# A change to a kernel

A Trainium2 kernel in Tile for eight cores. Each change is traced through the code before it is run; then its result is given, and at the end why.

## The inputs

From the reference program:

~~~python
D_MODEL = 1024
BATCH = 1
SEQ = 2048
DEPTH = 1
GRID_W = 64
CTX_LEN = 256
CHUNK = 64
GLA_HEADS = 4
GLA_DK = 64
GLA_DV = 128
GLA_GATE_RANK = 16
GLA_GATE_TAU = 16.0
RET_HEADS = 4
RET_DK = 128
RET_DV = 128
RET_GAMMA_EXP0 = 5
ROPE_BASE = 10000.0
N_EXPERTS = 16
EC_CAPACITY_FACTOR = 2
EXPERT_FF = 1408
N_ADA = 6
EPS = 1e-6
GLA_QK = GLA_HEADS * GLA_DK
GLA_V = GLA_HEADS * GLA_DV
RET_QK = RET_HEADS * RET_DK
RET_V = RET_HEADS * RET_DV
MIX_WIDTH = GLA_V + RET_V
IN_WIDTHS = (GLA_QK, GLA_QK, GLA_V, 2 * GLA_GATE_RANK, GLA_V, RET_QK, RET_QK, RET_V, RET_V)
IN_WIDTH = sum(IN_WIDTHS)
IN_SPLIT_POINTS = tuple(int(p) for p in np.cumsum(IN_WIDTHS)[:-1])
kernel_name = 'hybrid_gla_retention_ec_moe_dit_block'
F32 = jnp.float32
_drawn_inputs = setup_float32
def setup_float32(seed: int = 0) -> dict:
    key = jax.random.key(0)
    ks = jax.random.split(key, 24)
    n = lambda k, shape, s: jax.random.normal(k, shape, F32) * s
    logit0 = jnp.asarray(np.log(2.0 ** (RET_GAMMA_EXP0 + np.arange(RET_HEADS)) - 1.0), F32)
    return {
        'x': n(ks[0], (BATCH, SEQ, D_MODEL), 1.0),
        'c': n(ks[1], (BATCH, D_MODEL), 1.0),
        'ctx': n(ks[2], (BATCH, CTX_LEN, D_MODEL), 1.0),
        'c_ctx': n(ks[3], (D_MODEL,), 1.0),
        'w_ada': n(ks[4], (DEPTH, D_MODEL, N_ADA * D_MODEL), 0.02),
        'b_ada': n(ks[5], (DEPTH, N_ADA * D_MODEL), 0.02),
        'norm1_w': 1.0 + n(ks[6], (DEPTH, D_MODEL), 0.02),
        'w_in': n(ks[7], (DEPTH, D_MODEL, IN_WIDTH), D_MODEL ** -0.5),
        'gla_gate_w': n(ks[8], (DEPTH, 2, GLA_GATE_RANK, GLA_QK), GLA_GATE_RANK ** -0.5),
        'gla_gate_b': n(ks[9], (DEPTH, 2, GLA_QK), 0.1),
        'ret_decay_logit': logit0[None, None, :] + n(ks[10], (DEPTH, 2, RET_HEADS), 0.05),
        'gla_norm_w': 1.0 + n(ks[11], (DEPTH, GLA_V), 0.02),
        'ret_norm_w': 1.0 + n(ks[12], (DEPTH, RET_V), 0.02),
        'w_out': n(ks[13], (DEPTH, MIX_WIDTH, D_MODEL), MIX_WIDTH ** -0.5),
        'norm2_w': 1.0 + n(ks[14], (DEPTH, D_MODEL), 0.02),
        'w_router': n(ks[15], (DEPTH, D_MODEL, N_EXPERTS), D_MODEL ** -0.5),
        'w_exp_gate': n(ks[16], (DEPTH, N_EXPERTS, D_MODEL, EXPERT_FF), D_MODEL ** -0.5),
        'w_exp_up': n(ks[17], (DEPTH, N_EXPERTS, D_MODEL, EXPERT_FF), D_MODEL ** -0.5),
        'w_exp_down': n(ks[18], (DEPTH, N_EXPERTS, EXPERT_FF, D_MODEL), EXPERT_FF ** -0.5),
        'final_norm_w': 1.0 + n(ks[19], (D_MODEL,), 0.02),
    }
def setup_float32(seed=0):
    import zlib
    import numpy as np
    out = dict(_drawn_inputs(seed))
    spreads = {}
    factors = {'norm1_w': 4.719,
     'gla_gate_b': 5.069,
     'gla_norm_w': 8.0,
     'ret_norm_w': 8.0,
     'norm2_w': 5.996,
     'final_norm_w': 2.841}
    for name, (base, spread) in spreads.items():
        noise = np.random.default_rng([zlib.crc32(name.encode()), seed]).standard_normal(out[name].shape)
        drawn = base * np.exp(spread * noise) if base else spread * noise
        out[name] = jnp.asarray(drawn.astype(out[name].dtype))
    for name, factor in factors.items():
        out[name] = (out[name] * factor).astype(out[name].dtype)
    return out
def setup_inputs():
    return {k: jnp.asarray(v).astype(jnp.bfloat16) for k, v in setup_float32(0).items()}
~~~

## The kernel

This version passes the check below. Parts that the changes do not touch are left out, as marked.

~~~python
from contextlib import ExitStack
from itertools import chain as chain_
import ml_dtypes
import numpy as np
import concourse.bass as bass
from concourse import mybir
from concourse.kernels.custom_comms import mesh
BF = mybir.dt.bfloat16
F32 = mybir.dt.float32
I32 = mybir.dt.int32
AF = mybir.ActivationFunctionType
OP = mybir.AluOpType
AX = mybir.AxisListType
G8 = [list(range(8))]
ALL = ("core_a", "core_b", "hbm")
EPS = 1e-6
GQ, GK, GV, GZ, GG, RQ, RK, RV, RG = 0, 256, 512, 1024, 1056, 1568, 2080, 2592, 3104
NF = 11
NK4 = 8
def input_shard_spec():
    return {
        "x": (None, ALL, None),
        "w_ada": (None, None, ALL),
        "b_ada": (None, ALL),
        "w_exp_gate": (None, ALL, None, None),
        "w_exp_up": (None, ALL, None, None),
        "w_exp_down": (None, ALL, None, None),
    }
BFN = ml_dtypes.bfloat16
PA, PP = {}, {}
def _pack(parts, where):
    cols, off = [], 0
    for name, a in parts:
        if a.dtype == np.int32:
            a = np.ascontiguousarray(a).view(np.uint16).view(BFN)
        else:
            a = a.astype(BFN)
        where[name] = (off, off + a.shape[1])
        cols.append(a)
        off += a.shape[1]
    return np.ascontiguousarray(np.concatenate(cols, axis=1))
def _tables():
    n = np.arange(256)
    t = {}
    p, q = np.arange(128)[:, None], np.arange(128)[None, :]
    rel = n[None, :].astype(np.float32) - n[:, None]
    rf = np.where(rel >= 0, rel, 1e30).astype(np.float32)
    rb = np.where(rel <= 0, -rel, 1e30).astype(np.float32)
    fold = lambda a: a.reshape(2, 128, 256).transpose(1, 0, 2).reshape(128, 512)
    ip = np.stack([n + 1, 256 - n]).astype(np.float32).reshape(1, 512)
    tok = np.arange(256).reshape(2, 128).T
    posk = np.stack([255 - tok, tok], axis=2).astype(np.float32).reshape(128, 4)
    t["A"] = _pack(
        [
            ("rel", np.concatenate([fold(rf), fold(rb)], axis=1)),
            ("ip", np.broadcast_to(ip, (128, 512))),
            ("dbl", 1.0 + np.eye(128)),
            ("mask", (p <= q).astype(np.int32)),
        ],
        PA,
    )
    info = np.zeros((128, 2, 16, 4), np.float32)
    info[..., 0] = np.arange(128)[:, None, None]
    info[..., 1] = np.arange(16)[None, None, :]
    r64 = np.ones((128, 64), np.float32)
    r64[:, ::16] = 0.0
    kt = np.zeros((6, 16), np.float32)
    for s in range(6):
        kt[s] = np.arange(16) * 2.0 ** (-4 * (s + 1))
    t["P"] = _pack(
        [
            ("lt", (p < q).astype(np.float32)),
            ("io256", np.broadcast_to(n[None, :], (128, 256))),
            ("info", info.reshape(128, 128)),
            ("r64", r64),
            ("ktab", np.broadcast_to(kt.reshape(1, 96), (128, 96))),
            ("posk", posk),
        ],
        PP,
    )
    m = np.zeros((2, 256, 256), np.float32)
    m[0] = n[:, None] > n[None, :]
    m[1] = n[:, None] < n[None, :]
    t["mctx"] = m.astype(BFN)
    t["posc"] = np.stack([255 - n, n]).astype(np.float32)
    ang_n = 32
    inv = (10000.0 ** (-np.arange(ang_n, dtype=np.float32) / ang_n)).astype(np.float32)
    pos = np.arange(2048)
    ang = np.concatenate([(pos // 64)[:, None] * inv, (pos % 64)[:, None] * inv], axis=1).astype(np.float32)
    s = np.float32(128.0 ** -0.5)
    t["cs"] = np.stack([np.cos(ang), np.sin(ang), np.cos(ang) * s, np.sin(ang) * s], axis=1).astype(np.float32)
    t["ident"] = np.eye(128).astype(BFN)
    le, gt = (p <= q) * 1.0, (p > q) * 1.0
    ge, lt_ = (p >= q) * 1.0, (p < q) * 1.0
    t["tri"] = np.stack([gt, lt_, le - 0.5, ge - 0.5, le, ge], axis=1).astype(np.float32)
    t["pid256"] = np.broadcast_to((np.arange(8) * 256.0)[:, None, None], (8, 128, 1)).astype(np.float32).copy()
    return t
def kernel(tc, ins, outs, dump=None):
    nc = tc.nc
    T = {k: nc.inline_tensor(v, name="tab_" + k) for k, v in _tables().items()}
    sync, act, dve, pool, pe = nc.sync, nc.scalar, nc.vector, nc.gpsimd, nc.tensor
    def bc(ap, shape):
        return ap.to_broadcast(shape)
    with ExitStack() as es:
        persist = es.enter_context(tc.sbuf_pool(name="persist", bufs=1))
        poolW = es.enter_context(tc.sbuf_pool(name="poolW", bufs=1))
        dramp = es.enter_context(tc.tile_pool(name="dramp", bufs=1, space=bass.MemoryType.DRAM))
        psR = es.enter_context(tc.psum_pool(name="psR", bufs=8))
        esA = ExitStack()
        poolA = esA.enter_context(tc.sbuf_pool(name="poolA", bufs=1))
        def rot(shape, dt=F32, name="rot"):
            return psR.tile(shape, dt, name=name, tag="rot")
        def quad(name):
            return [[rot([128, 512], F32, name) for _ in range(2)] for _ in range(2)]
        def k4t_(shape, dt, name):
            return poolA.tile(shape, dt, name=name, tag="kb4", bufs=NK4)
        act.preload_act_table_set("natural_log_exp_and_others")
        pid_s = sync.partition_id()
        dir_s, head_s = pid_s % 2, pid_s // 2
        pid_v = dve.partition_id()
        dir_v = pid_v % 2
        pid_a = act.partition_id()
        dir_a = pid_a % 2
        SYNC = mybir.DependencyInfo(mybir.DependencyClass.Sync, mybir.DependencyReason.DATA)
        chain = []
        def bulk(out, in_, window=3):
            d = sync.dma_start(out=out, in_=in_)
            if len(chain) >= window:
                tc.add_manual_dep(d.ins, chain[-window].ins.name, SYNC, reason="bounded queue of loads")
            chain.append(d)
            return d
        def after(d, ins):
            tc.add_manual_dep(d.ins, ins.ins.name, SYNC, reason="load behind the exchange")
        identt = persist.tile([128, 128], BF, name="ident")
        ident = identt[:]
        rows = poolA.tile([30, 128], BF, name="rows")
        rows2 = poolA.tile([16, 128], BF, name="rows2")
        r128 = lambda ap: ap.rearrange("(k p) -> k p", p=128)
        xt = persist.tile([128, 2, 1024], BF, name="xt")
        act.dma_start(out=rows[0:8, :], in_=r128(ins["c"][0, :]))
        sync.dma_start(out=ident, in_=T["ident"][:, :])
        act.dma_start(out=rows[8:16, :], in_=r128(ins["c_ctx"][:]))
        pool.dma_start(out=rows[16:22, :], in_=r128(ins["b_ada"][0, :]))
        pool.dma_start(out=rows[22:30, :], in_=r128(ins["norm1_w"][0, :]))
        bulk(xt[:], ins["x"][0].rearrange("(t p) d -> p t d", p=128))
        wada = poolW.tile([128, 8, 768], BF, name="wada", offset=57856)
        for k in range(0, 8, 4):
            bulk(wada[:, k : k + 4, :], ins["w_ada"][0, k * 128 : (k + 4) * 128, :].rearrange("(k p) n -> p k n", p=128))
        tabP = persist.tile([128, PP["posk"][1]], BF, name="tabP")
        bulk(tabP[:], T["P"][:, :])
        def tp_(name):
            a, b = PP[name]
            return tabP[:, a:b]
        lt, io256, info, r64, ktab, posk = [tp_(n) for n in ("lt", "io256", "info", "r64", "ktab", "posk")]
        lgl = poolA.tile([128, 9], BF, name="lgl")
        sync.dma_start(out=lgl[:, 0:8], in_=ins["ret_decay_logit"][:].rearrange("o d h -> o (d h)").partition_broadcast(128).rearrange("q o c -> q (o c)"))
        sync.dma_start(out=lgl[:, 8:9], in_=ins["ret_decay_logit"][0, bass.ds(dir_s, 1), bass.ds(head_s, 1)].partition_broadcast(128).rearrange("q o c -> q (o c)"))
        wgrp = {}
        off = 0
        for a, b in ((GV, GG), (GQ, GV), (RK, RV), (RV, RG), (RQ, RK), (GG, RQ), (RG, 3616)):
            wgrp[a] = (poolW.tile([128, 8, b - a], BF, name=f"win{a}", offset=off), a, b)
            off += 16 * (b - a)
        w_in3 = ins["w_in"][0].rearrange("(k p) n -> p k n", p=128)
        def load_cols(a, b):
            for k in range(0, 8, 4):
                bulk(wgrp[a][0][:, k : k + 4, :], w_in3[:, k : k + 4, a:b])
        gwz = poolA.tile([33, 2, 256], BF, name="gwz")
        pool.memset(gwz[:], 0.0)
        sync.dma_start(out=gwz[0:16, 0, :], in_=ins["gla_gate_w"][0, 0])
        sync.dma_start(out=gwz[16:32, 1, :], in_=ins["gla_gate_w"][0, 1])
        sync.dma_start(out=gwz[32:33, :, :], in_=ins["gla_gate_b"][0:1])
        load_cols(GV, GG)
        tri = poolA.tile([128, 6, 128], F32, name="tri")
        bulk(tri[:], T["tri"][:, :, :])
        load_cols(GQ, GV)
        load_cols(RK, RV)
        csr = poolA.tile([128, 2, 4, 64], F32, name="csr")
        bulk(csr[:], T["cs"][bass.ds(pid_s * 256, 256), :, :].rearrange("(t p) a f -> p t a f", p=128))
        load_cols(RV, RG)
        sync.dma_start(out=rows2[0:8, :], in_=r128(ins["norm2_w"][0, :]))
        sync.dma_start(out=rows2[8:12, :], in_=r128(ins["gla_norm_w"][0, :]))
        sync.dma_start(out=rows2[12:16, :], in_=r128(ins["ret_norm_w"][0, :]))
        ct = k4t_([128, 2, 1024], BF, "ct")
        bulk(ct[:], ins["ctx"][0].rearrange("(t p) d -> p t d", p=128))
        wctx = poolA.tile([128, 8, 464], BF, name="wctx")
        bulk(wctx[:, :, 448:464], w_in3[:, :, bass.ds(dir_s * 16 + GZ, 16)])
        for dst, base, n in ((0, GK, 64), (64, GV, 128), (192, RK, 128), (320, RV, 128)):
            bulk(wctx[:, :, dst : dst + n], w_in3[:, :, bass.ds(head_s * n + base, n)])
        gwc = poolA.tile([17, 64], BF, name="gwc")
        sync.dma_start(out=gwc[0:16, :], in_=ins["gla_gate_w"][0, bass.ds(dir_s, 1), :, bass.ds(head_s * 64, 64)].rearrange("o r c -> (o r) c"))
        sync.dma_start(out=gwc[16:17, :], in_=ins["gla_gate_b"][0, bass.ds(dir_s, 1), bass.ds(head_s * 64, 64)])
        mctx = poolA.tile([128, 2, 256], BF, name="mctx")
        sync.dma_start(out=mctx[:], in_=T["mctx"][bass.ds(dir_s, 1), :, :].rearrange("o (s p) t -> p (o s) t", p=128))
        posc = poolA.tile([128, 2], F32, name="posc")
        sync.dma_start(out=posc[:], in_=T["posc"][bass.ds(dir_s, 1), :].rearrange("o (t p) -> p (o t)", p=128), allow_slow_non_contiguous=True)
        load_cols(RQ, RK)
        tabA = poolA.tile([128, PA["mask"][1]], BF, name="tabA")
        bulk(tabA[:], T["A"][:, :])
        def ta_(name):
            a, b = PA[name]
            return tabA[:, a:b]
        rel, ip, dbl = [ta_(n) for n in ("rel", "ip", "dbl")]
        maskf = ta_("mask").bitcast(I32)
        load_cols(RG, 3616)
        load_cols(GG, RQ)
        wr = persist.tile([128, 8, 16], BF, name="wr")
        fnw = persist.tile([128, 1024], BF, name="fnw")
        pidf = persist.tile([128, 1], F32, name="pidf")
        def load_late():
            wout = poolW.tile([128, 8, 1024], BF, name="wout", offset=57856)
            bulk(wr[:], ins["w_router"][0].rearrange("(k p) e -> p k e", p=128))
            for k in range(0, 8, 2):
                bulk(wout[:, k : k + 2, :], ins["w_out"][0, k * 128 : (k + 2) * 128, :].rearrange("(k p) n -> p k n", p=128))
            bulk(fnw[:], ins["final_norm_w"][:].partition_broadcast(128))
            bulk(pidf[:], T["pid256"][bass.ds(pid_s, 1), :, :].rearrange("o p c -> (o p) c"))
            return wout
        ones = persist.tile([128, 128], BF, name="ones")
        pool.memset(ones[:], 1.0)
        zer = poolA.tile([128, 1], BF, name="zer")
        pool.memset(zer[:], 0.0)
        epst = persist.tile([128, 1], F32, name="epst")
        pool.memset(epst[:], EPS)
        def rstd(ap, scale=1.0, bias=0.0):
            act.activation(ap, ap, AF.Ln, scale=scale, bias=bias)
            act.activation(ap, ap, AF.Exp, scale=-0.5)
        onef = poolA.tile([128, 1], F32, name="onef")
        pool.memset(onef[:], 1.0)
        esM = ExitStack()
        esM.enter_context(tc.manual_schedule(engines={mybir.EngineType.PE, mybir.EngineType.Activation, mybir.EngineType.DVE}))
        cps = rot([128, 30], BF, "cps")
        pe.transpose(cps[:], rows[:], ident[0:30, 0:30])
        cols = persist.tile([128, 46], F32, name="cols")
        act.copy(cols[:, 0:30], cps[:])
        s16 = poolA.tile([128, 16], F32, name="s16")
        s16b = poolA.tile([128, 16], F32, name="s16b")
# ... lines 236 to 239 left out
        mv = poolA.tile([128, 8, 4], BF, name="mv")
# ... lines 241 to 243 left out
        def norm_a(src, name):
            ss = poolA.tile([128, 2], F32, name=name + "ss")
            xn = k4t_([128, 2, 1024], BF, name + "xn")
            for t in range(2):
                act.activation(xn[:, t, :], src[:, t, :], AF.Square, accum_out=ss[:, t : t + 1])
                rstd(ss[:, t : t + 1], 1.0 / 1024, epst[:])
            for t in range(2):
                dve.tensor_scalar_mul(xn[:, t, :], src[:, t, :], ss[:, t : t + 1])
            return xn
        def norm_b(xn):
            tps = []
            for kk in range(2):
                tp = rot([128, 4, 256], BF, "tp")
                tps.append(tp)
            for t in range(2):
                for k in range(8):
                    pe.transpose(tps[k // 4][:, k % 4, t * 128 : (t + 1) * 128], xn[:, t, k * 128 : (k + 1) * 128], ident)
            return tps
        def norm_c(tps, dstT, which, split):
            for K in range(8):
                src = tps[K // 4][:, K % 4, :]
                if split[K] == "a":
                    act.activation(dstT[:, K, :], src, AF.Identity, bias=mod[:, K, which : which + 1], scale=A1[:, K, which : which + 1])
                else:
                    dve.tensor_scalar(dstT[:, K, :], src, A1[:, K, which : which + 1], mod[:, K, which : which + 1], OP.mult, OP.add)
        xn = norm_a(xt, "nx")
# ... lines 270 to 274 left out
        modl = poolA.tile([128, 6, 2], F32, name="modl")
        modt = poolA.tile([128, 6, 2], F32, name="modt")
        dve.tensor_tensor(modt[:], aps[:, :, 2:4], bc(cols[:, 16:22].unsqueeze(2), [128, 6, 2]), OP.add)
        dve.tensor_tensor(modl[:], aps[:, :, 0:2], modt[:], OP.add)
        modall = poolA.tile([128, 8, 12], F32, name="modall")
        mesh.tile_mesh_allgather_device(tc, modall[:], modl[:].rearrange("p i s -> p (i s)"), "R p f -> S p R f", replica_groups=G8)
        wout = load_late()
        def log_sigmoid(dst, src, tmp):
            act.activation(tmp, src, AF.Abs)
            act.activation(tmp, tmp, AF.Exp, scale=-1.0)
            act.activation(tmp, tmp, AF.Ln, bias=1.0)
            dve.scalar_tensor_tensor(dst, src, 0.0, tmp, OP.min, OP.subtract)
        lg = poolA.tile([128, 9], F32, name="lg")
        lgt = poolA.tile([128, 9], F32, name="lgt")
        log_sigmoid(lg[:], lgl[:], lgt[:])
        deck = poolA.tile([128, 2, 2, 4], F32, name="deck")
# ... lines 291 to 295 left out
        A1 = poolA.tile([128, 8, 2], F32, name="A1")
# ... lines 297 to 301 left out
        def wcol(k, col, n):
            for t, a, b in wgrp.values():
                if a <= col < b:
                    return t[:, k, col - a : col - a + n]
        def proj(col, t):
            ps = rot([128, 512], F32, "pps")
            for k in range(8):
                pe.matmul(ps[:], hT[:, k, t * 128 : (t + 1) * 128], wcol(k, col, 512), start=(k == 0), stop=(k == 7))
            return ps
        def projT(col, m=128):
            ps = rot([128, 2, 256], F32, "ptp")
            for c in range(2 if m == 128 else 1):
                for k in range(8):
                    pe.matmul(ps[0:m, c, :], wcol(k, col + c * 128, m), hT[:, k, :], start=(k == 0), stop=(k == 7))
            return ps
        gv = poolA.tile([128, 2, 512], BF, name="gv")
        rv = poolA.tile([128, 2, 512], BF, name="rv")
        gzT = poolA.tile([33, 256], BF, name="gzT")
        pool.memset(gzT[:], 1.0)
        qk = poolA.tile([128, 2, 512], BF, name="qk_", tag="qk", bufs=1)
        kr = poolA.tile([128, 2, 512], BF, name="kr", tag="kr", bufs=1)
        q1, k2, q3 = [poolA.tile([128, 2, 2, 256], BF, name=n) for n in ("q1", "k2", "q3")]
        k4 = poolA.tile([128, 2, 2, 256], BF, name="k4_", tag="k4", bufs=1)
        Gd = poolA.tile([128, 8], F32, name="Gd")
# ... lines 326 to 329 left out
        def gla_pre(t):
            l = poolA.tile([128, 512], F32, name="la", tag="la", bufs=2)
            sp = poolA.tile([128, 512], F32, name="sp", tag="sp", bufs=2)
            ps = rot([128, 512], F32, "pre")
            pe.matmul(ps[:], gzT[:, t * 128 : (t + 1) * 128], gwz[:].rearrange("r d c -> r (d c)"), start=True, stop=True)
            act.activation(sp[:], ps[:], AF.Abs)
            act.activation(sp[:], sp[:], AF.Exp, scale=-1.0)
            act.activation(sp[:], sp[:], AF.Ln, bias=1.0)
            dve.scalar_tensor_tensor(l[:], ps[:], 0.0, sp[:], OP.min, OP.subtract)
            la.append(l)
        def gla_cum(t, kind):
            ps = rot([128, 512], F32, "cum")
            for d in range(2):
                pe.matmul(ps[:, d * 256 : (d + 1) * 256], tri[:, kind * 2 + d, :], la[t][:, d * 256 : (d + 1) * 256], start=True, stop=True)
            return ps
        def gla_exp(ps, sc):
            E = poolA.tile([128, 512], BF, name="E", tag="eb", bufs=4)
            act.activation(E[:], ps[:], AF.Exp, scale=sc)
            return E
        def gla_mul(eng, dst, t, lo, E):
            base = qk[:, t, lo : lo + 256].unsqueeze(1)
            eng.tensor_tensor(dst, bc(base, [128, 2, 256]), E[:].rearrange("p (d c) -> p d c", d=2), OP.mult)
        def gla_T(src, dst, eng):
            tp = rot([128, 8, 128], BF, "gtp")
            for t in range(2):
                for a in range(4):
                    pe.transpose(tp[:, a * 2 + t, :], src[t][:, a // 2, (a % 2) * 128 : (a % 2 + 1) * 128], ident)
            dv = dst[:].rearrange("p d c (t i) -> p (d c t) i", t=2)
            if eng is act:
                act.copy(dv, tp[:])
            else:
                dve.tensor_copy(dv, tp[:])
        def rope(ps, t, dst, ci):
            psv = ps[:].rearrange("p (h c f) -> p h c f", h=4, c=2)
            rt = k4t_([128, 2, 4, 2, 64], F32, "rt")
            t1, t2 = rt[:, 0], rt[:, 1]
            cosb = bc(csr[:, t, ci, :].unsqueeze(1).unsqueeze(1), [128, 4, 2, 64])
            sinb = bc(csr[:, t, ci + 1, :].unsqueeze(1).unsqueeze(1), [128, 4, 2, 64])
            dve.tensor_tensor(t1, psv, cosb, OP.mult)
            dve.tensor_tensor(t2, psv, sinb, OP.mult)
            dv = dst[:, t, :].rearrange("p (h c f) -> p h c f", h=4, c=2)
            pool.tensor_tensor(dv[:, :, 0, :], t1[:, :, 0, :], t2[:, :, 1, :], OP.subtract)
            pool.tensor_tensor(dv[:, :, 1, :], t2[:, :, 0, :], t1[:, :, 1, :], OP.add)
        def headT(src, dst):
            tp = rot([128, 4, 256], BF, "htp")
            for h in range(4):
                for t in range(2):
                    pe.transpose(tp[:, h, t * 128 : (t + 1) * 128], src[:, t, h * 128 : (h + 1) * 128], ident)
            act.copy(dst[:], tp[:])
# ... lines 379 to 382 left out
        def proj_k(t):
            ps = rot([128, 256], F32, "pk")
            for k in range(8):
                pe.matmul(ps[:], hT[:, k, t * 128 : (t + 1) * 128], wcol(k, GK, 256), start=(k == 0), stop=(k == 7))
            return ps
        pgk = [proj_k(t) for t in range(2)]
        prk = [proj(RK, 0)]
# ... lines 390 to 421 left out
        for a in range(4):
            d, c = a // 2, a % 2
            ps = rot([128, 2, 256], F32, "lg")
            for t in range(2):
                pe.matmul(ps[:, t, :], k4[:, t, d, c * 128 : (c + 1) * 128], gv[:, t, c * 256 : (c + 1) * 256], start=True, stop=True)
            first, second = (0, 1) if d == 0 else (1, 0)
            act.copy(Lf[:, a, :], ps[:, first, :])
            dve.scalar_tensor_tensor(
                blobg[:, c, :, d, 128:256],
# ... lines 431 to 443 left out
        for hp in range(2):
# ... lines 445 to 450 left out
            if hp:
                dve.tensor_copy(blob[:, hp * 4 : hp * 4 + 4, 0:128], ps[:])
            else:
                act.copy(blob[:, hp * 4 : hp * 4 + 4, 0:128], ps[:])
        if dump:
            dump("blob", blob)
        recv = k4t_([128, 8, 264], BF, "recv")
        mesh.tile_mesh_alltoall_device(tc, recv[:], blob[:], replica_groups=G8)
        hcT = k4t_([128, 8, 256], BF, "hcT")
        norm_c(ctp, hcT, 1, "vvvvaaaa")
        if dump:
            dump("hcT", hcT)
        decc = poolA.tile([128, 3], F32, name="decc")
# ... lines 464 to 466 left out
        gzc = poolA.tile([17, 256], BF, name="gzc")
# ... lines 468 to 472 left out
        kvc = poolA.tile([128, 2, 448], BF, name="kvc")
# ... lines 474 to 483 left out
        DT = poolA.tile([128, 4, 512], BF, name="DT")
        for h in range(4):
            e12 = poolA.tile([128, 2, 512], BF, name="e12", tag="sp", bufs=2)
# ... lines 487 to 494 left out
        cla = poolA.tile([128, 2, 64], F32, name="cla")
        clt = poolA.tile([128, 2, 64], F32, name="clt")
        log_sigmoid(cla[:], psg[:], clt[:])
        clh = poolA.tile([128, 2, 2, 64], BF, name="clh")
# ... lines 499 to 509 left out
        cw = poolA.tile([128, 2, 64], F32, name="cw")
        act.activation(cw[:], pse[:], AF.Exp, scale=1.0 / 16)
        kd2 = poolA.tile([128, 2, 2, 64], BF, name="kd2")
        kdr = poolA.tile([128, 2, 128], BF, name="kdr")
# ... lines 514 to 522 left out
        Sall = poolA.tile([128, 4, 256], F32, name="Sall")
# ... lines 524 to 526 left out
        Dg = poolA.tile([128, 8], F32, name="Dg")
# ... lines 528 to 539 left out
        rs = k4t_([128, 8, 256], BF, "rs")
        mesh.tile_mesh_alltoall_device(tc, rs[:], snd[:], replica_groups=G8)
        if dump:
            dump("rs", rs)
        tmp = {}
        for nm, src, sc, lo, eng in (("q1", pz, 1.0 / 16, 0, dve), ("k2", pz, -1.0 / 16, 256, pool), ("q3", pb, 1.0 / 16, 0, dve)):
            tmp[nm] = poolA.tile([128, 2, 2, 256], BF, name="t" + nm, tag="tq", bufs=3)
# ... lines 547 to 553 left out
        A2c = persist.tile([128, 8], F32, name="A2c")
        dve.scalar_tensor_tensor(A2c[:], mod[:, 32:40, 0], 1.0, cols[:, 30:38], OP.add, OP.mult)
        B2c = persist.tile([128, 8], F32, name="B2c")
        dve.tensor_copy(B2c[:], mod[:, 24:32, 0])
        rc = poolA.tile([128, 3, 8], F32, name="rc")
# ... lines 559 to 561 left out
        rch = poolA.tile([128, 2, 24], BF, name="rch")
# ... lines 563 to 565 left out
        g5b = persist.tile([128, 1024], F32, name="g5b")
        g2b = poolA.tile([128, 1024], BF, name="g2b", tag="sp", bufs=2)
        wrA = poolA.tile([128, 8, 2, 16], BF, name="wrA")
        wrf = poolA.tile([128, 8, 16], F32, name="wrf")
# ... lines 570 to 584 left out
        cB = poolA.tile([128, 16], F32, name="cB")
# ... lines 586 to 589 left out
        qr = poolA.tile([128, 2, 512], BF, name="qr", tag="kr", bufs=1)
# ... lines 591 to 593 left out
        decq = poolA.tile([128, 2, 4, 256], BF, name="decq")
# ... lines 595 to 597 left out
        krT = poolA.tile([128, 4, 256], BF, name="krT", tag="k4", bufs=1)
        headT(kr, krT)
        qrT = poolA.tile([128, 4, 256], BF, name="qrT", tag="qk", bufs=1)
        headT(qr, qrT)
        P = poolA.tile([128, 2, 2, 2, 128], BF, name="P", tag="tq", bufs=3)
# ... lines 603 to 615 left out
        PR = DT
# ... lines 617 to 634 left out
        def load_e(dst, src, nk, step=2):
            first = None
            for a in range(0, nk, step):
                b = min(nk, a + step)
                d = bulk(dst[:, a:b, :], src[a * 128 : b * 128, :].rearrange("(k p) f -> p k f", p=128))
                first = first or d
            return first
        wg[0] = poolW.tile([128, 8, 1408], BF, name="wg0", offset=0)
        load_e(wg[0], ins["w_exp_gate"][0, 0], 8)
        wu[0] = poolW.tile([128, 8, 1408], BF, name="wu0", offset=22528)
# ... lines 645 to 658 left out
        for t in range(2):
            for c in range(2):
                for q in range(2):
                    rows_ = slice(q * 64, (q + 1) * 64)
                    cols_ = slice(q * 128, (q + 1) * 128)
                    for d in range(2):
                        u = 4 * c + 2 * q + d
                        a = d * 2 + c
                        if t == d:
                            dve.tensor_copy(Sbd[rows_, d, c, t, cols_], rs[rows_, u, 128:256])
                        else:
                            dve.scalar_tensor_tensor(Sbd[rows_, d, c, t, cols_], rs[rows_, u, 128:256], Gd[rows_, a * 2 + d : a * 2 + d + 1], Lf[rows_, a, cols_], OP.mult, OP.add)
        for t in range(2):
# ... lines 672 to 679 left out
        x1 = persist.tile([128, 2, 1024], F32, name="x1")
        h2 = persist.tile([128, 2, 1024], BF, name="h2")
        h2d = dramp.tile([2048, 1024], BF, name="h2d")
        h2dv = h2d[:].rearrange("(r t p) d -> p r t d", r=8, p=128)
        st = poolA.tile([128, 2, 8], F32, name="st")
        mu = poolA.tile([128, 2, 4], F32, name="mu")
        mu2 = poolA.tile([128, 2, 4], F32, name="mu2")
        on = poolW.tile([128, 2, 1024], BF, name="on", offset=45056)
        oT = poolW.tile([128, 8, 256], BF, name="oT", offset=49152)
        ss2 = poolA.tile([128, 2, 2], F32, name="ss2")
        rs2 = poolA.tile([128, 2], F32, name="rs2")
        x1b = poolW.tile([128, 2, 1024], BF, name="x1b", offset=53248)
        h2T = k4t_([128, 8, 256], BF, "h2T")
        aff = poolA.tile([128, 2, 16], F32, name="aff")
        lo_ = poolA.tile([128, 2, 2, 16], F32, name="lo_")
        smx = poolA.tile([128, 2, 3], F32, name="smx")
        ov_ = lambda t, g: o[t][g][:].rearrange("p (h f) -> p h f", h=4)
        def hn_sq(t):
            sq = poolA.tile([128, 512], F32, name="sqr", tag="la", bufs=2)
            act.activation(sq[:], o[t][1][:], AF.Square)
            for h in range(4):
                act.activation(on[:, t, h * 128 : (h + 1) * 128], ov_(t, 0)[:, h, :], AF.Square, accum_out=st[:, t, h : h + 1])
            return sq
        def hn_stats(t, sq):
            dve.tensor_reduce(mu[:, t, :], ov_(t, 1), AX.X, OP.add)
            dve.tensor_scalar_mul(mu[:, t, :], mu[:, t, :], 1.0 / 128)
            dve.tensor_reduce(st[:, t, 4:8], sq[:].rearrange("p (h f) -> p h f", h=4), AX.X, OP.add)
            dve.tensor_scalar(st[:, t, :], st[:, t, :], 1.0 / 128, EPS, OP.mult, OP.add)
            dve.tensor_mul(mu2[:, t, :], mu[:, t, :], mu[:, t, :])
            dve.tensor_sub(st[:, t, 4:8], st[:, t, 4:8], mu2[:, t, :])
            rstd(st[:, t, :])
        def hn_apply(t):
            dve.scalar_tensor_tensor(mu2[:, t, :], mu[:, t, :], -1.0, st[:, t, 4:8], OP.mult, OP.mult)
            for h in range(4):
                act.activation(on[:, t, 512 + h * 128 : 512 + (h + 1) * 128], ov_(t, 1)[:, h, :], AF.Identity, bias=mu2[:, t, h : h + 1], scale=st[:, t, 4 + h : 5 + h])
            dve.tensor_tensor(on[:, t, 0:512].rearrange("p (h f) -> p h f", h=4), ov_(t, 0), bc(st[:, t, 0:4].unsqueeze(2), [128, 4, 128]), OP.mult)
            dve.tensor_mul(on[:, t, 0:512], on[:, t, 0:512], sg[:, t, 0:512])
            dve.tensor_mul(on[:, t, 512:1024], on[:, t, 512:1024], sg[:, t, 512:1024])
            tp = rot([128, 8, 128], BF, "otp")
            for k in range(8):
                pe.transpose(tp[:, k, :], on[:, t, k * 128 : (k + 1) * 128], ident)
            act.copy(oT[:, 0:4, t * 128 : (t + 1) * 128], tp[:, 0:4, :])
            dve.tensor_copy(oT[:, 4:8, t * 128 : (t + 1) * 128], tp[:, 4:8, :])
        def out_proj(t):
            pss = []
            for hf in range(2):
                ps = rot([128, 512], F32, "wo")
                pe.matmul(ps[:], ident, xt[:, t, hf * 512 : (hf + 1) * 512], start=True, stop=False)
                for k in range(8):
                    pe.matmul(ps[:], oT[:, k, t * 128 : (t + 1) * 128], wout[:, k, hf * 512 : (hf + 1) * 512], start=False, stop=(k == 7))
                pss.append(ps)
            return pss
        def x1_evac(t, pss):
            dve.tensor_copy(x1b[:, t, 0:512], pss[0][:])
# ... lines 734 to 740 left out
            for hf in range(2):
                sq = poolA.tile([128, 512], F32, name="sq2", tag="sp", bufs=2)
                act.activation(sq[:], pss[hf][:], AF.Square, accum_out=ss2[:, t, hf : hf + 1])
            dve.tensor_copy(h2T[:, 0:4, t * 128 : (t + 1) * 128], tps[0][:])
            act.copy(h2T[:, 4:8, t * 128 : (t + 1) * 128], tps[1][:])
            dve.tensor_add(rs2[:, t : t + 1], ss2[:, t, 0:1], ss2[:, t, 1:2])
            rstd(rs2[:, t : t + 1], 1.0 / 1024, epst[:])
        def router(t):
            pl = rot([128, 32], F32, "pl")
            for k in range(8):
                pe.matmul(pl[:], h2T[:, k, t * 128 : (t + 1) * 128], wrA[:, k].rearrange("p a b -> p (a b)"), start=(k == 0), stop=(k == 7))
            dve.scalar_tensor_tensor(lo_[:, t, 0, :], pl[:, 0:16], rs2[:, t : t + 1], cB[:], OP.mult, OP.add)
            dve.scalar_tensor_tensor(lo_[:, t, 1, :], pl[:, 16:32], rs2[:, t : t + 1], lo_[:, t, 0, :], OP.mult, OP.add)
            dve.tensor_reduce(smx[:, t, 0:1], lo_[:, t, 1, :], AX.X, OP.max, negate=True)
            act.activation(aff[:, t, :], lo_[:, t, 1, :], AF.Exp, bias=smx[:, t, 0:1], accum_out=smx[:, t, 1:2])
            dve.reciprocal(smx[:, t, 2:3], smx[:, t, 1:2])
            dve.tensor_scalar_mul(aff[:, t, :], aff[:, t, :], smx[:, t, 2:3])
# ... lines 758 to 769 left out
        affall = persist.tile([128, 8, 32], F32, name="affall")
        mesh.tile_mesh_allgather_device(tc, affall[:], aff[:].rearrange("p t e -> p (t e)"), "R p f -> S p R f", replica_groups=G8)
        for t, pss in ((0, pss0), (1, pss1)):
            act.copy(x1[:, t, 512:1024], pss[1][:])
            dve.tensor_copy(x1[:, t, 0:512], pss[0][:])
            act.mul(h2[:, t, 512:1024], pss[1][:], rs2[:, t : t + 1])
            dve.tensor_scalar_mul(h2[:, t, 0:512], pss[0][:], rs2[:, t : t + 1])
        for t in range(2):
            mesh.tile_mesh_allgather_device(tc, h2dv[:, :, t, :], h2[:, t, :], "R p d -> S p R d", replica_groups=G8)
        if dump:
            dump("affall", affall)
            dump("x1", x1)
            dump("h2", h2)
        esM.close()
        def evac(k, out, in_):
            if k >= 4:
                act.activation(out, in_, AF.Identity, bias=B2c[:, k : k + 1], scale=A2c[:, k : k + 1])
            else:
                dve.tensor_scalar(out, in_, A2c[:, k : k + 1], B2c[:, k : k + 1], OP.mult, OP.add)
        esA.close()
        poolB = es.enter_context(tc.sbuf_pool(name="poolB", bufs=1, reuse_waits="tile"))
        esN = ExitStack()
        esN.enter_context(tc.manual_schedule(engines={mybir.EngineType.PE, mybir.EngineType.Activation, mybir.EngineType.DVE, mybir.EngineType.SP}))
        affv = affall[:].rearrange("p r (t e) -> p e (r t)", t=2)
        infov = info.rearrange("p (e t c) -> p e t c", e=2, t=16)
        idxf = persist.tile([128, 4], F32, name="idxf")
        idx = persist.tile([128, 4], I32, name="idx")
        gate = persist.tile([128, 4], F32, name="gate")
        xe = [poolB.tile([128, 2, 1024], BF, name="xe", tag="xe", bufs=2) for _ in range(2)]
        xeT = poolB.tile([128, 8, 512], BF, name="xeT", tag="xeT", bufs=1)
        OH = poolB.tile([128, 3, 128, 16], BF, name="OH", tag="OH", bufs=1)
        zero1 = persist.tile([128, 1], F32, name="zero1")
# ... lines 802 to 804 left out
        def topk(e):
            P_ = lambda shape, dt, name: poolB.tile(shape, dt, name=name, tag=name, bufs=2)
# ... lines 807 to 810 left out
            for p in range(6):
# ... lines 812 to 814 left out
                cnt = P_([128, 15], BF, "cnt")
                with nc.allow_low_precision(reason="counts of at most 16 are exact in bf16"):
                    dve.tensor_reduce(cnt[:], cmp[:], AX.X, OP.add)
                pc = rot([128, 15], F32, "pc")
# ... lines 819 to 874 left out
        def gather_T(e):
            for kk in range(2):
                tp = rot([128, 4, 256], BF, "xtp")
                for k in range(4):
                    for hf in range(2):
                        pe.transpose(tp[:, k, hf * 128 : (hf + 1) * 128], xe[e][:, hf, (kk * 4 + k) * 128 : (kk * 4 + k + 1) * 128], ident)
                for k in range(4):
                    evac(kk * 4 + k, xeT[:, kk * 4 + k, e * 256 : (e + 1) * 256], tp[:, k, :])
        for _ in topk(0):
            pass
        wd[0] = poolW.tile([128, 11, 1024], BF, name="wd0", offset=45056)
        first = load_e(wd[0], ins["w_exp_down"][0, 0], NF)
        after(first, gl[0])
        wg[1] = poolB.tile([128, 8, 1408], BF, name="wg1", tag="wg1", bufs=1)
        load_e(wg[1], ins["w_exp_gate"][0, 1], 8)
        wu[1] = poolB.tile([128, 8, 1408], BF, name="wu1", tag="wu1", bufs=1)
        load_e(wu[1], ins["w_exp_up"][0, 1], 8)
        wd[1] = poolB.tile([128, 11, 1024], BF, name="wd1")
# ... lines 893 to 896 left out
        Hs = [poolB.tile([128, NF, 256], BF, name="H", tag="H", bufs=1) for _ in range(1)]
        def ffn(e, steps):
            H = Hs[0]
            pend = None
            for f in range(NF):
                ps = rot([128, 2, 256], F32, "gu")
                for i, wt in ((0, wg[e]), (1, wu[e])):
                    for k in range(8):
                        pe.matmul(ps[:, i, :], wt[:, k, f * 128 : (f + 1) * 128], xeT[:, k, e * 256 : (e + 1) * 256], start=(k == 0), stop=(k == 7))
                next(steps, None)
                s = poolB.tile([128, 256], F32, name="s", bufs=2)
                act.activation(s[:], ps[:, 0, :], AF.Silu)
                if pend:
                    dve.tensor_mul(*pend)
                pend = (H[:, f, :], s[:], ps[:, 1, :])
            dve.tensor_mul(*pend)
        def down(e, hf, dh):
            ps = rot([128, 512], F32, "dn")
            for f in range(NF):
                pe.matmul(ps[:], Hs[0][:, f, hf * 128 : (hf + 1) * 128], wd[e][:, f, dh * 512 : (dh + 1) * 512], start=(f == 0), stop=(f == NF - 1))
            a = e * 2 + hf
            if ye[e] is None:
                ye[e] = poolB.tile([128, 2, 1024], BF, name="ye", tag="xe", bufs=2)
            dve.scalar_tensor_tensor(ye[e][:, hf, dh * 512 : (dh + 1) * 512], ps[:], gate[:, a : a + 1], g5b[:, dh * 512 : (dh + 1) * 512], OP.mult, OP.mult)
        k256 = persist.tile([128, 9], F32, name="k256")
        pool.tensor_scalar(k256[:], io256[:, 0:9], 256.0, None, OP.mult)
        tokS = persist.tile([128, 10], BF, name="tokS")
        tokR = persist.tile([128, 10], BF, name="tokR")
        tokF = persist.tile([128, 10], F32, name="tokF")
        mxc = persist.tile([128, 2], F32, name="mxc")
        own, wpos, tok = [None, None], [None, None], [None, None]
        SEL = [None, None]
        perm = lambda ap: ap.rearrange("p (s b a) -> p b s a", s=4, b=4)
        def sel_build(e):
            D = poolB.tile([128, 2, 2], F32, name="D", bufs=2)
            ov = poolB.tile([128, 2], F32, name="ov", bufs=2)
            dve.tensor_scalar(ov[:], wpos[e][:], 63.5, 4096.0, OP.is_ge, OP.mult)
            dve.scalar_tensor_tensor(D[:, 0, :], own[e][:], 64.0, wpos[e][:], OP.mult, OP.add)
            dve.tensor_add(D[:, 0, :], D[:, 0, :], ov[:])
            dve.tensor_scalar_add(D[:, 1, :], D[:, 0, :], -256.0)
            SEL[e] = poolW.tile([128, 2, 4, 128], BF, name="SEL", offset=36864) if e else poolB.tile([128, 2, 4, 128], BF, name="SEL")
            for hf in range(2):
                for sh in range(2):
                    dve.tensor_scalar(SEL[e][:, hf, :, sh * 64 : (sh + 1) * 64].rearrange("p b (s a) -> p b s a", s=4), perm(io256), D[:, sh, hf : hf + 1], None, OP.is_equal)
        def tok_select(e):
            ptok = rot([128, 4], F32, "ptok")
            for b in range(4):
                for hf in range(2):
                    pe.matmul(ptok[:, b : b + 1], SEL[e][:, hf, b, :], tok[e][:, hf : hf + 1], start=(hf == 0), stop=(hf == 1))
            return ptok
        def windows(e):
            P_ = lambda shape, dt, name: poolB.tile(shape, dt, name=name, tag=name, bufs=2)
            ix = idxf[:, e * 2 : e * 2 + 2]
            ge = P_([128, 2, 9], BF, "gew")
            dve.tensor_tensor(ge[:], bc(ix.unsqueeze(2), [128, 2, 9]), bc(k256[:].unsqueeze(1), [128, 2, 9]), OP.is_ge)
            ow = P_([128, 2, 8], BF, "ow")
            dve.tensor_sub(ow[:], ge[:, :, 0:8], ge[:, :, 1:9])
            own[e] = P_([128, 2], F32, "own")
            dve.tensor_reduce(own[e][:], ge[:, :, 1:8], AX.X, OP.add)
            tok[e] = P_([128, 2], BF, "tok")
            dve.scalar_tensor_tensor(tok[e][:], own[e][:], -256.0, ix, OP.mult, OP.add)
            pw = rot([128, 3, 8], F32, "pw")
            pe.matmul(pw[:, 0, :], lt, ow[:, 0, :], start=True, stop=True)
            pe.matmul(pw[:, 1, :], lt, ow[:, 1, :], start=True, stop=False)
            pe.matmul(pw[:, 1, :], ones[:], ow[:, 0, :], start=False, stop=True)
            pe.matmul(pw[:, 2, :], ones[:], ow[:, 0, :], start=True, stop=False)
            pe.matmul(pw[:, 2, :], ones[:], ow[:, 1, :], start=False, stop=True)
            yield
            prod = P_([128, 2, 8], F32, "prod")
            dve.tensor_tensor(prod[:], pw[:, 0:2, :], ow[:], OP.mult)
            wpos[e] = P_([128, 2], F32, "wpos")
            dve.tensor_reduce(wpos[e][:], prod[:], AX.X, OP.add)
            dve.tensor_reduce(mxc[:, e : e + 1], pw[:, 2, :], AX.X, OP.max)
            sel_build(e)
            yield
            ptok = tok_select(e)
            yield
            dve.tensor_copy(tokS[:, e * 4 : e * 4 + 4], ptok[:])
        OHT = poolW.tile([128, 8, 256], BF, name="OHT", offset=32768)
        def tok_exchange():
            dve.tensor_max(tokS[:, 8:9], mxc[:, 0:1], mxc[:, 1:2])
            dve.tensor_max(tokS[:, 9:10], mxc[:, 0:1], mxc[:, 1:2])
            mesh.tile_mesh_alltoall_device(tc, tokR[:], tokS[:], "R (S a) c -> S (R a) c", replica_groups=G8)
            yield
        def oht_build():
            pool.tensor_copy(tokF[:], tokR[:])
            for i in range(8):
                pool.tensor_scalar(OHT[:, i, :], io256, tokF[:, i : i + 1], None, OP.is_equal)
        snd = [poolW.tile([128, 4, 1024], BF, name=f"snd{e}", offset=16384 * e) for e in range(2)]
        rcv = [poolW.tile([128, 4, 1024], BF, name=f"rcv{e}", offset=16384 * e + 8192) for e in range(2)]
        def select(e, dh):
            sl = slice(dh * 512, (dh + 1) * 512)
            for b in range(4):
                ps = rot([128, 512], F32, "sel")
                for hf in range(2):
                    pe.matmul(ps[:], SEL[e][:, hf, b, :], ye[e][:, hf, sl], start=(hf == 0), stop=(hf == 1))
                if b % 2:
                    act.copy(snd[e][:, b, sl], ps[:])
                else:
                    dve.tensor_copy(snd[e][:, b, sl], ps[:])
            mesh.tile_mesh_alltoall_device(tc, rcv[e][:, :, sl], snd[e][:, :, sl], "R (S a) b c -> S (R a) b c", replica_groups=G8, stream=f"win{dh}")
        def combine(e, t, dh, first, last):
            for b in range(4):
                pe.matmul(y[t][dh][:], OHT[:, e * 4 + b, t * 128 : (t + 1) * 128], rcv[e][:, b, dh * 512 : (dh + 1) * 512], start=(first and b == 0), stop=(last and b == 3), skip_group_check=True)
        steps = chain_(topk(1), windows(0), windows(1), tok_exchange())
        ffn(0, steps)
        down(0, 0, 0)
        next(steps, None)
        down(0, 1, 0)
        next(steps, None)
        down(0, 0, 1)
        gather_T(1)
        next(steps, None)
        down(0, 1, 1)
        select(0, 0)
        select(0, 1)
        ffn(1, steps)
        oht_build()
        down(1, 0, 0)
        down(1, 1, 0)
        down(1, 0, 1)
        select(1, 0)
        down(1, 1, 1)
        act.preload_act_table_set("natural_log_exp_and_others")
        y = quad("y")
        for dh in range(2):
            combine(0, 0, dh, True, False)
        select(1, 1)
        for dh in range(2):
            combine(0, 1, dh, True, False)
        for dh in range(2):
            for t in range(2):
                combine(1, t, dh, False, True)
        fo = poolB.tile([128, 4, 1024], BF, name="fo", tag="xeT", bufs=1)
        fss = persist.tile([128, 2], F32, name="fss")
        outv = outs[0][0].rearrange("(r t p) d -> p r t d", r=8, p=128)
        for t in range(2):
            for dh in range(2):
                dve.tensor_add(x1[:, t, dh * 512 : (dh + 1) * 512], x1[:, t, dh * 512 : (dh + 1) * 512], y[t][dh][:])
            act.activation(fo[:, 2 + t, :], x1[:, t, :], AF.Square, accum_out=fss[:, t : t + 1])
            rstd(fss[:, t : t + 1], 1.0 / 1024, epst[:])
            dve.scalar_tensor_tensor(fo[:, t, :], x1[:, t, :], fss[:, t : t + 1], fnw[:], OP.mult, OP.mult)
            fin_ = poolB.tile([128, 8, 1408], BF, name=f"fin{t}", tag=("wg1", "wu1")[t], bufs=1)
            fin = fin_[:].rearrange("p a b -> p (a b)")[:, 0:8192].rearrange("p (a b) -> p a b", a=8)
            mesh.tile_mesh_allgather_device(tc, fin, fo[:, t, :], "R p d -> S p R d", replica_groups=G8)
            sync.dma_start(out=outv[:, :, t, :], in_=fin)
        esN.close()
~~~

## The check

Each version is built for the chip and then run in the instruction-level simulator with its race detector on. The run must end, and the outputs must be finite and agree with the reference within bounds. A version can fail by a data race, a semaphore race, a deadlock, NaN or inf, wrong values, a read of memory that it has not written, or a refusal by the build. The simulator fills memory that was never written with NaN and refuses most reads of bytes that still belong to an earlier tile. Tile gives a tile its slot at its first write; tiles of one tag take their slots in the order in which the code first writes them, while other ready work may be reordered; a deadlock over slots is found when the kernel is built.

## Change 1, to the kernel above

~~~diff
--- before.py
+++ after.py
@@ -5,6 +5,7 @@
 import concourse.bass as bass
 from concourse import mybir
 from concourse.kernels.custom_comms import mesh
+from concourse.libnrt import CoreAddress, get_dma_mask_from_physical, logical_to_physical_core_id
 BF = mybir.dt.bfloat16
 F32 = mybir.dt.float32
 I32 = mybir.dt.int32
@@ -95,6 +96,10 @@
     t["tri"] = np.stack([gt, lt_, le - 0.5, ge - 0.5, le, ge], axis=1).astype(np.float32)
     t["pid256"] = np.broadcast_to((np.arange(8) * 256.0)[:, None, None], (8, 128, 1)).astype(np.float32).copy()
     return t
+def rank0_links(arm):
+    first = arm.logical - arm.logical % 8
+    phys = [logical_to_physical_core_id(first + r, 0) for r in range(8)]
+    return CoreAddress.from_physical(phys[0]), [get_dma_mask_from_physical(p, phys[0]) for p in phys]
 def kernel(tc, ins, outs, dump=None):
     nc = tc.nc
     T = {k: nc.inline_tensor(v, name="tab_" + k) for k, v in _tables().items()}
@@ -1027,17 +1032,26 @@
         for dh in range(2):
             for t in range(2):
                 combine(1, t, dh, False, True)
-        fo = poolB.tile([128, 4, 1024], BF, name="fo", tag="xeT", bufs=1)
+        fsq = poolB.tile([128, 2, 1024], BF, name="fsq", tag="xeT", bufs=1)
         fss = persist.tile([128, 2], F32, name="fss")
         outv = outs[0][0].rearrange("(r t p) d -> p r t d", r=8, p=128)
         for t in range(2):
             for dh in range(2):
                 dve.tensor_add(x1[:, t, dh * 512 : (dh + 1) * 512], x1[:, t, dh * 512 : (dh + 1) * 512], y[t][dh][:])
-            act.activation(fo[:, 2 + t, :], x1[:, t, :], AF.Square, accum_out=fss[:, t : t + 1])
+            act.activation(fsq[:, t, :], x1[:, t, :], AF.Square, accum_out=fss[:, t : t + 1])
             rstd(fss[:, t : t + 1], 1.0 / 1024, epst[:])
-            dve.scalar_tensor_tensor(fo[:, t, :], x1[:, t, :], fss[:, t : t + 1], fnw[:], OP.mult, OP.mult)
             fin_ = poolB.tile([128, 8, 1408], BF, name=f"fin{t}", tag=("wg1", "wu1")[t], bufs=1)
             fin = fin_[:].rearrange("p a b -> p (a b)")[:, 0:8192].rearrange("p (a b) -> p a b", a=8)
-            mesh.tile_mesh_allgather_device(tc, fin, fo[:, t, :], "R p d -> S p R d", replica_groups=G8)
-            sync.dma_start(out=outv[:, :, t, :], in_=fin)
+            dve.scalar_tensor_tensor(fin[:, 0, :], x1[:, t, :], fss[:, t : t + 1], fnw[:], OP.mult, OP.mult)
+            with tc.collective(replica_groups=G8, shared_outs=[fin[:, 1:8, :]], sems=1, stream=f"out{t}") as cc:
+                (got,) = cc.sems
+                for arm in tc.SwitchCoreId([mybir.EngineType.Pool, mybir.EngineType.SP], n=128):
+                    rank = arm.logical % 8
+                    root, links = rank0_links(arm)
+                    if rank:
+                        cc.remote_dma(fin[:, rank, :], fin[:, 0, :], remote_sem=got, pid=root.pnc, routing_id=root.rid, dma_engine_mask=links[rank])
+                    else:
+                        cc.wait_entry_barrier(synchronizes=[fin[:, 1:8, :]])
+                        cc.wait_inc(got, sum(m.bit_count() for m in links[1:]), acquire=[fin[:, 1:8, :]])
+                        sync.dma_start(out=outv[:, :, t, :], in_=fin)
         esN.close()
~~~

### Trace

1. The diff, hunk by hunk.
 - The import adds `CoreAddress`, `get_dma_mask_from_physical` and `logical_to_physical_core_id`.
 - `rank0_links(arm)` returns the address of rank 0 and eight engine masks, one for each rank's route to rank 0.
 - `fo` [128,4,1024] becomes `fsq` [128,2,1024], still tag `xeT`, bufs=1.
 - The Square scratch moves from `fo[:, 2 + t, :]` to `fsq[:, t, :]`.
 - The normalised result goes to `fin[:, 0, :]` instead of `fo[:, t, :]`, after `fin_` is made from tag `wg1` (t=0) or `wu1` (t=1).
 - The allgather becomes a hand-written collective with one semaphore `got`, shared output `fin[:, 1:8, :]` and stream `out0` or `out1`. Ranks 1 to 7 send; rank 0 waits and stores `outv`.

2. Space and tags. `xeT` is 8*512*2 = 8192 bytes per partition. `fo` was 8192 and `fsq` is 4096, so the slot stays 8192. `fin_` is 8*1408*2 = 22528 bytes as before, with 8192 of its 11264 elements used. No tag grows.

3. Slot reuse of `xeT`. The last readers of `xeT` are the gate and up matmuls of `ffn(1)`. The first write of `fsq` is the Square at t=0, a tile write that Tile orders behind the release of `xeT`. The indices are 0 and 1 in a dimension of 2. Closed.

4. The new DVE write. At t=0, `fin[:, 0, :]` is a [128,1024] bf16 view at elements 0 to 1023 of slot `wg1`. The inputs are `x1` F32, the scalar `fss[:, 0:1]` and `fnw` BF, all in SBUF at partition 0. The shapes and memories are those of the removed instruction. Could it overwrite `wg[1]` while PE still reads it? It is the first write of the new tile in that slot, so it waits for the `ffn(1)` matmuls. The same holds for `wu1` at t=1.

5. Order inside the loop. The Square writes `fss[:, t]`, `rstd` runs Ln and Exp on it, and then DVE reads it. Only the lines that create `fin_` and its view `fin` now stand before the DVE operation, and they emit no write. The two tiles use different slots, so t=1 does not wait for the store of t=0.

6. Who writes which part of `fin`. Rank 0's DVE writes `fin[:, 0, :]` with its own 128 tokens. Rank 1 sends its local `fin[:, 0, :]` to `fin[:, 1, :]` on rank 0, rank 4 to `fin[:, 4, :]`, and rank 7 to `fin[:, 7, :]`. Local source slot 0 and remote destination slot `rank` are different indices, and the seven destinations are disjoint. On rank 0 slots 0 to 7 are all filled. The store then maps r=rank, t, p to token 256r+128t+p, which matches how `x` is loaded by `(t p)` within a 256-row shard. The values are in the right order.

7. Does the remote write reach rank 0 before its `wg1` slot is free? `shared_outs=[fin[:, 1:8, :]]` names exactly the remotely written range, and the collective owns an entry barrier. Rank 0 takes part by `cc.wait_entry_barrier(synchronizes=[fin[:, 1:8, :]])`. The senders print no separate wait, so their remote DMA has to be held by the same collective's entry. The Trainium skill does not say how that barrier is carried. The printed declaration covers the correct bytes and all eight ranks through G8. No line contradicts it, but this remains a risk.

8. Semaphore arithmetic. The Trainium skill's DMA page says that each participating engine's last descriptor adds 1 after its data, and that only the full count means all data has landed. Here a sender restricts itself to `links[rank]`, and the receiver waits for the sum of `bit_count()` over `links[1:]`, seven masks. Were each mask to hold 2 engines, the wait would be 14; with 16 engines each it would be 112. Could an early part of one sender satisfy the wait for another? The wait is for the total of all seven, so no proper subset meets it. `links[0]` is left out, and rank 0 sends nothing. Sender and receiver call the same function with the same `first`, so the masks agree. Whether a masked remote DMA adds one per engine of the mask is not printed; the count is built on that rule.

9. Could t=0 increments satisfy the wait of t=1? Each trip opens its own collective with `sems=1` and its own stream, `out0` or `out1`. A sender that is ahead increments the semaphore of `out1`, not that of `out0`. Closed.

10. Local order on rank 0. `sync.dma_start` reads all of `fin`. Slot 0 comes from the local DVE write, a tracked tile access. Slots 1 to 7 come from the remote writes, and `acquire=[fin[:, 1:8, :]]` ties them to the wait. On a sender the remote DMA reads `fin[:, 0, :]`, which is also tracked. Slots 1 to 7 of a sender stay unwritten, but nothing there reads them.

11. Deadlock question. Rank 0 waits on SP for seven sends of t=0. The senders need rank 0's entry signal, which depends on the release of `wg1`, and not on the SP wait. DVE and ACT work for t=1 has no dependence on the t=0 store. No cycle appears. The switch covers Pool and SP, the engines of the sends and of the store.

12. Transfer legality. Both ends are SBUF, bf16, with 128 partitions in dim 0 and a contiguous row of 2048 bytes. There is no cast, no transpose and no PSUM operand. The page on hangs warns about crossbar transposes beside remote writes; no DMA transpose is printed here.

13. Output on ranks 1 to 7. Formerly every rank stored the whole of `outs[0]`; now only rank 0 does. If every rank's copy is compared, seven are unwritten and the failure is certain. The input spec shards only inputs, and the result is one full, replicated array. The name `rank0_links` and the complete gather into rank 0 fit a result taken from rank 0. No printed line asks for the other copies, so this is the main residual doubt.

14. Weighing. Slots, indices, tile order and semaphore totals close. The riskiest new access is the remote write into `fin[:, rank, :]` of rank 0, closed by `shared_outs`, the entry barrier and `acquire` over the same range. Unwritten outputs on ranks 1 to 7 are the first fault to expect if the forecast is wrong, ahead of a barrier or count error. The forecast is a pass, with moderate confidence.

Verdict before the run: it passes the check (chance of passing: 66 in 100).

### Result

The version passed the check.

## Why change 1 passed

A near version read memory that it had not written, or went out of bounds:

~~~text
concourse.bass_interp.WorkerFailure: Worker process crashed during simulation: 2 (exit code 1), 3 (exit code 1), 4 (exit code 1), 5 (exit code 1), 6 (exit code 1), 7 (exit code 1), 8 (exit code 1)
Worker 2 raised RuntimeError: Attempt to read data for sbuf tensor fin0_2442 (id: 275) accessed memory that's potentially conflicting with
- wg1_1466 (line 893, id: 185)
(The other workers' errors are in this exception's `raised`, and on stderr.)
~~~

From that version to this one:

~~~diff
--- before.py
+++ after.py
@@ -1046,5 +1046,5 @@
             with tc.collective(replica_groups=G8, shared_outs=[fin[:, 1:8, :]], sems=1, stream=f"out{t}") as cc:
                 (got,) = cc.sems
-                for arm in tc.SwitchCoreId([mybir.EngineType.Pool], n=128):
+                for arm in tc.SwitchCoreId([mybir.EngineType.Pool, mybir.EngineType.SP], n=128):
                     rank = arm.logical % 8
                     root, links = rank0_links(arm)
@@ -1054,4 +1054,4 @@
                         cc.wait_entry_barrier(synchronizes=[fin[:, 1:8, :]])
                         cc.wait_inc(got, sum(m.bit_count() for m in links[1:]), acquire=[fin[:, 1:8, :]])
-            sync.dma_start(out=outv[:, :, t, :], in_=fin)
+                        sync.dma_start(out=outv[:, :, t, :], in_=fin)
         esN.close()
~~~

The gather is now one-sided. Ranks 1 to 7 write `fin[:, 0, :]` locally, and their slots 1 to 7 receive nothing. The place most easily broken is the store, whose source is all of `fin`.

The near version issued `sync.dma_start(out=outv[:, :, t, :], in_=fin)` after the switch, on every core. The workers listed as crashed are seven, 2 to 8. Worker 2's message names a read of `fin0_2442` whose bytes potentially conflict with `wg1_1466`. That is the slot given by tag `wg1`: on the senders slots 1 to 7 still belonged to the expert weights. Worker 1 is absent from the list; that it is rank 0 is likely, not printed.

Here the store stands inside the `else` arm, and `mybir.EngineType.SP` joins the switch so that a SP instruction can stand there. Only rank 0 reads all of `fin`.

On rank 0, `cc.wait_inc(..., acquire=[fin[:, 1:8, :]])` by itself executes nothing. It makes the later store, which reads those bytes, wait for the announced total of the seven masks' bits. The DMA page's rule is that only the full count means the data has landed. Slot 0 is ordered as a tracked local write, and `shared_outs` with the entry barrier covers reuse of the `wg1` and `wu1` slots.

On a chip. No chip run of this version is shown, and a pass in the simulator leaves that open.

The trace in hindsight. Step 10 decided it: the sender's slots "stay unwritten, but nothing there reads them", which is what the moved store makes true.

Step 11's "SP wait" is the store's and not `cc.wait_inc`'s: that call holds no engine by default, and the store, issued from SP and reading the acquired slots, is what waits for the count.

The pass settles, for the simulator, step 8's doubt about one increment per engine of the mask, step 7's about the entry barrier, and step 13's: outputs unwritten on ranks 1 to 7 are accepted. Steps 7, 8 and 13 rested partly on guesses about the builder or the check. The masks of 2 and 16 engines were examples; 7*2=14 and 7*16=112 are right.

To carry over. When an allgather becomes a gather to one rank, check that every read of the received slots stands in the receiving rank's arm, with that arm's engine in the switch and the slots in `acquire=`.
